# A change to a kernel

A Trainium2 kernel in Tile. Each change is traced through the code before it is run; then its result is given, and at the end why.

## The inputs

From the reference program:

~~~python
D_MODEL = 1024
BATCH = 1
SEQ = 512
DEPTH = 2
SSD_EXPAND = 2
SSD_INNER = SSD_EXPAND * D_MODEL
SSD_HEAD_DIM = 64
SSD_HEADS = SSD_INNER // SSD_HEAD_DIM
SSD_GROUPS = 4
SSD_STATE = 128
SSD_CONV = 5
SSD_CHUNK = 128
SSD_CONV_CH = SSD_INNER + 2 * SSD_GROUPS * SSD_STATE
DIFF_HEAD_DIM = 64
DIFF_HEADS = D_MODEL // (2 * DIFF_HEAD_DIM)
DIFF_WIDTH = DIFF_HEADS * 2 * DIFF_HEAD_DIM
Q_BLOCK = 128
ROPE_THETA = 10000.0
MEM_TOKENS = 256
CROSS_HEADS = 4
CROSS_HEAD_DIM = D_MODEL // CROSS_HEADS
CROSS_WIDTH = CROSS_HEADS * CROSS_HEAD_DIM
N_BRANCH = 3
IN_COLS = (SSD_INNER + SSD_CONV_CH + 2 * SSD_HEADS + 4 * DIFF_WIDTH
           + 2 * CROSS_WIDTH + N_BRANCH * D_MODEL)
DEEPNORM_ALPHA = (2 * DEPTH) ** 0.25
DEEPNORM_BETA = (8 * DEPTH) ** -0.25
NORM_EPS = 1e-5
kernel_name = 'hybrid_ssd_diffattn_memxattn_deepnorm'
~~~

The reference program's inputs, by name, type and shape:

~~~text
x: float32 [1, 512, 1024]
mem: float32 [1, 256, 1024]
positions: int32 [1, 512]
w_in: float32 [2, 1024, 14400]
conv_w: float32 [2, 5, 3072]
conv_b: float32 [2, 3072]
dt_bias: float32 [2, 2, 32]
a_log: float32 [2, 2, 32]
d_skip: float32 [2, 32]
ssd_norm_w: float32 [2, 2048]
diff_lam: float32 [2, 4, 64]
diff_norm_w: float32 [2, 128]
w_mem_kv: float32 [2, 1024, 2048]
w_br_ssd: float32 [2, 2048, 1024]
w_br_diff: float32 [2, 1024, 1024]
w_br_cross: float32 [2, 1024, 1024]
gate_b: float32 [2, 3, 1024]
w_out: float32 [2, 1024, 1024]
ln_g: float32 [2, 1024]
ln_b: float32 [2, 1024]
~~~

## The kernel

This version passes the check below.

~~~python
import math
from contextlib import ExitStack
import numpy as np
import concourse.bass as bass
import concourse.bacc as bacc
import concourse.tile as tile
from concourse import mybir
from concourse.bass_utils import run_bass_kernel_spmd
F32 = mybir.dt.float32
F32R = mybir.dt.float32r
I32 = mybir.dt.int32
AF = mybir.ActivationFunctionType
ALU = mybir.AluOpType
AX = mybir.AxisListType
PSUM = bass.MemoryType.PSUM
DRAM = bass.MemoryType.DRAM
P = 128
S = 512
D = 1024
KC = D // P
NL = 2
M = 256
EPS = 1e-5
ALPHA = (2 * NL) ** 0.25
NH = 32
UZ, UXS, UB, UC, UQ, UK, UV, UDG, UCQ, UCG, UGL = 0, 16, 32, 36, 40, 48, 56, 64, 72, 80, 88
UMK, UMV, UBS, UBD, UBC, UO, NU = 112, 120, 128, 144, 152, 160, 168
PCW, PCB, PNW, PGB, PDN, PLG, PLB, PDS, NP_ = 0, 120, 144, 160, 184, 185, 193, 201, 217
CID, CTF, CTB, CON, CINV, CSG, NCST = 0, 128, 256, 384, 512, 513, 514
def bc(ap, shape):
    return ap.broadcast_to(shape)
class Net:
    def __init__(self, ctx, tc, a, out):
        self.tc, self.nc, self.a, self.out = tc, tc.nc, a, out
        self.plan = []
        E = ctx.enter_context
        pool = tc.tile_pool
        self.cp = E(pool(name="cp", bufs=1))
        self.wp = E(pool(name="wp", bufs=2))
        self.xp = E(pool(name="xp", bufs=1))
        self.dp = E(pool(name="dp", bufs=2, space=DRAM))
        self.pj = E(pool(name="pj", bufs=3, space=PSUM))
        self.pm = E(pool(name="pm", bufs=3, space=PSUM))
        self.pt = E(pool(name="pt", bufs=2, space=PSUM))
        self.n = 0
    def t(self, pool, shape, tag, dt=F32, bufs=None):
        self.n += 1
        kw = {} if bufs is None else {"bufs": bufs}
        return pool.tile(shape, dt, tag=tag, name=f"{tag}_{self.n}", **kw)
    def bank(self, pool, tag):
        return self.t(pool, [P, 512], tag)
    def tt(self, out, a, b, op, eng=None):
        (eng or self.nc.vector).tensor_tensor(out=out, in0=a, in1=b, op=op)
    def stt(self, out, a, s, b, op0, op1):
        self.nc.vector.scalar_tensor_tensor(out=out, in0=a, scalar=s, in1=b, op0=op0, op1=op1)
    def ts(self, out, a, s1, op0, s2=None, op1=None, eng=None):
        kw = {} if op1 is None else {"op1": op1}
        (eng or self.nc.vector).tensor_scalar(out=out, in0=a, scalar1=s1, scalar2=s2, op0=op0, **kw)
    def act(self, out, a, f=AF.Copy, **kw):
        self.nc.scalar.activation(out=out, in_=a, func=f, **kw)
    def split(self, h, l, x):
        self.act(h, x)
        self.tt(l, x, h, ALU.subtract)
    def mm(self, out, a, b, first=True, last=True):
        self.nc.tensor.matmul(out=out, lhsT=a, rhs=b, start=first, stop=last)
    def mm3(self, out, ah, al, bh, bl, first, last):
        self.mm(out, al, bh, first, False)
        self.mm(out, ah, bl, False, False)
        self.mm(out, ah, bh, False, last)
    def tr(self, out, x):
        self.nc.tensor.transpose(out=out, in_=x, identity=self.ident)
    def rsqrt(self, pool, x, n):
        y = self.t(pool, [P, n], "rs_y")
        u = self.t(pool, [P, n], "rs_u")
        q = self.t(pool, [P, n], "rs_q")
        self.ts(q.bitcast(I32), x.bitcast(I32), 1, ALU.logical_shift_right)
        self.ts(y.bitcast(I32), q.bitcast(I32), -1.0, ALU.mult, float(0x5F3759DF), ALU.add)
        self.ts(u, x, -0.5, ALU.mult)
        for _ in range(4):
            self.tt(q, y, y, ALU.mult)
            self.tt(q, q, u, ALU.mult)
            self.stt(y, q, 1.5, y, ALU.add, ALU.mult)
        return y
    def T(self, fn, unit=None):
        self.plan.append((unit, fn))
    def emit(self, look_raw=3, look=2):
        units = [u for u, _ in self.plan if u is not None]
        raws, done, k = {}, {}, 0
        def ahead(upto_raw, upto):
            for i in range(len(raws), min(upto_raw, len(units))):
                r = self.t(self.wp, [P, 1024], "wr", bufs=3)
                self.nc.sync.dma_start(out=r, in_=self.a["wu"][units[i][0], units[i][1]])
                raws[i] = r
            for i in range(len(done), min(upto, len(units))):
                h = self.t(self.wp, [P, 1024], "wh", F32R, bufs=3)
                l = self.t(self.wp, [P, 1024], "wl", F32R, bufs=3)
                self.split(h, l, raws[i])
                done[i] = (h, l)
        for u, fn in self.plan:
            ahead(k + look_raw + (u is not None), k + look + (u is not None))
            if u is None:
                fn()
            else:
                fn(*done[k])
                k += 1
    def proj(self, wh, wl, rh=None, rl=None, n=512):
        rh, rl = (self.xh, self.xl) if rh is None else (rh, rl)
        ps = self.bank(self.pj, "pj")
        for k in range(KC):
            c = slice(k * P, (k + 1) * P)
            self.mm3(ps[:, :n], wh[:, c], wl[:, c], rh[:, k, :], rl[:, k, :], k == 0, k == KC - 1)
        return ps[:, :n]
    def setup(self):
        nc, a = self.nc, self.a
        cst = self.t(self.cp, [P, NCST], "cst")
        nc.sync.dma_start(out=cst, in_=a["cst"])
        self.ident = cst[:, CID:CID + P]
        self.tf = cst[:, CTF:CTF + P]
        self.tb = cst[:, CTB:CTB + P]
        self.ones = cst[:, CON:CON + P]
        self.cos = self.t(self.cp, [P, S], "cos")
        self.sin = self.t(self.cp, [P, S], "sin")
        self.xh = self.t(self.xp, [P, KC, S], "xh", F32R)
        self.xl = self.t(self.xp, [P, KC, S], "xl", F32R)
        with self.tc.tile_pool(name="s0", bufs=1, reuse_waits="tile") as sp:
            for k in range(KC):
                x0 = self.t(sp, [P, S], "x0", bufs=3)
                nc.sync.dma_start(out=x0, in_=a["xT"][:, k, :])
                self.split(self.xh[:, k, :], self.xl[:, k, :], x0)
            self.rope_tables(sp, cst)
    def rope_tables(self, sp, cst):
        nc = self.nc
        MAGIC = 1.5 * 2.0 ** 23
        pi = self.t(sp, [P, S], "pi", I32)
        nc.sync.dma_start(out=pi, in_=self.a["pos"].broadcast_to([P, S]))
        T = lambda nm: self.t(sp, [P, S], nm)
        ang, m, m1, r, k, tot = T("ang"), T("m"), T("m1"), T("r"), T("k"), T("tot")
        nc.vector.tensor_copy(out=ang, in_=pi)
        self.ts(ang, ang, cst[:, CINV:CINV + 1], ALU.mult)
        def bits(v, n):
            f, e = math.frexp(v)
            return math.ldexp(round(f * 2 ** n), e - n)
        tau = 2.0 * math.pi
        tau_lo = 2.4492935982947064e-16
        t1 = bits(tau, 12)
        t2 = bits(tau - t1, 12)
        t3 = tau - t1 - t2 + tau_lo
        def rnd(o, x, s):
            self.ts(o, x, s, ALU.mult, MAGIC, ALU.add)
            self.ts(o, o, MAGIC, ALU.subtract)
        def wrap(x):
            rnd(k, x, 1.0 / tau)
            for part in (t1, t2, t3):
                self.stt(x, k, -part, x, ALU.mult, ALU.add)
        rnd(m, ang, 1.0 / 4096.0)
        self.stt(tot, m, -4096.0, ang, ALU.mult, ALU.add)
        wrap(tot)
        rnd(m1, m, 1.0 / 1024.0)
        self.stt(m, m1, -1024.0, m, ALU.mult, ALU.add)
        for mult, e in ((m, 12), (m1, 22)):
            c = math.remainder(2.0 ** e, tau)
            c -= tau_lo * round((2.0 ** e - c) / tau)
            c1 = bits(c, 12)
            c2 = bits(c - c1, 12)
            c3 = c - c1 - c2
            self.ts(r, mult, c1, ALU.mult)
            wrap(r)
            for part in (c2, c3):
                self.stt(r, mult, part, r, ALU.mult, ALU.add)
            self.tt(tot, tot, r, ALU.add)
        wrap(tot)
        lim = 3.1415925
        self.ts(r, tot, 0.5, ALU.mult)
        self.ts(tot, tot, lim, ALU.min, -lim, ALU.max)
        self.act(self.sin, tot, AF.Sin)
        self.ts(self.sin, self.sin, cst[:, CSG:CSG + 1], ALU.mult)
        self.act(r, r, AF.Sin)
        self.tt(r, r, r, ALU.mult)
        self.ts(self.cos, r, -2.0, ALU.mult, 1.0, ALU.add)
    def layer_params(self, l):
        nc, a = self.nc, self.a
        pr = self.t(self.cp, [P, NP_], "pr", bufs=2)
        nc.sync.dma_start(out=pr, in_=a["pk"][l])
        self.par = pr
        self.hgb = self.t(self.cp, [P, 24], "hgb", bufs=2)
        self.ts(self.hgb, pr[:, PGB:PGB + 24], 0.5, ALU.mult)
        self.hcw = self.t(self.cp, [P, 144], "hcw", bufs=2)
        self.ts(self.hcw, pr[:, PCW:PCW + 144], 0.5, ALU.mult)
    def mem_kv(self, l):
        def load():
            self.mp_ctx = ExitStack()
            mp = self.mp = self.mp_ctx.enter_context(self.tc.tile_pool(name="memp", bufs=2, reuse_waits="tile"))
            self.mh = self.t(mp, [P, KC, M], "mh", F32R, bufs=1)
            self.ml = self.t(mp, [P, KC, M], "ml", F32R, bufs=1)
            for k in range(0, KC, 2):
                m0 = self.t(mp, [P, 2, M], "m0")
                self.nc.sync.dma_start(out=m0, in_=self.a["memT"][:, k:k + 2, :])
                self.split(self.mh[:, k:k + 2, :], self.ml[:, k:k + 2, :], m0)
            self.dk = self.t(self.dp, [2, KC, P, M], "dmk")
            self.dv = self.t(self.dp, [2, KC, P, M], "dmv")
        def key(j):
            def f(wh, wl):
                ps = self.proj(wh, wl, self.mh, self.ml, M)
                o = self.t(self.mp, [P, 2, M], "mo", F32R, bufs=3)
                self.split(o[:, 0, :], o[:, 1, :], ps)
                for i in range(2):
                    self.nc.sync.dma_start(out=self.dk[i, j], in_=o[:, i, :].bitcast(F32))
            return f
        def val(j):
            def f(wh, wl):
                ps = self.proj(wh, wl, self.mh, self.ml, M)
                v = self.t(self.mp, [P, M], "mv")
                self.act(v, ps)
                pt = self.bank(self.pt, "pt")
                for i in range(2):
                    self.tr(pt[:, i * P:(i + 1) * P], v[:, i * P:(i + 1) * P])
                o = self.t(self.mp, [P, 2, M], "mo", F32R, bufs=3)
                self.split(o[:, 0, :], o[:, 1, :], pt[:, :M])
                for i in range(2):
                    self.nc.sync.dma_start(out=self.dv[i, j], in_=o[:, i, :].bitcast(F32))
            return f
        self.T(load)
        for j in range(KC):
            self.T(key(j), (l, UMK + j))
        for j in range(KC):
            self.T(val(j), (l, UMV + j))
        self.T(lambda: self.mp_ctx.close())
    def dt_tables(self, l):
        nc, a, sp = self.nc, self.a, self.xp
        tp_ctx = ExitStack()
        tp = tp_ctx.enter_context(self.tc.tile_pool(name="dtp", bufs=1, reuse_waits="tile"))
        w = self.t(tp, [P, KC, 64], "wdt")
        nc.sync.dma_start(out=w, in_=a["wdt"][l])
        wh = self.t(tp, [P, KC, 64], "wdth", F32R)
        wl = self.t(tp, [P, KC, 64], "wdtl", F32R)
        self.split(wh, wl, w)
        al = self.t(tp, [P, 64], "al")
        nc.sync.dma_start(out=al, in_=a["alog"][l:l + 1].broadcast_to([P, 64]))
        db = self.t(tp, [P, 64], "db")
        nc.sync.dma_start(out=db, in_=a["dtb"][l:l + 1].broadcast_to([P, 64]))
        self.act(al, al, AF.Exp)
        N = 256
        ps = self.bank(self.pj, "pj")
        for c in range(4):
            q = slice(c * P, (c + 1) * P)
            o = ps[:, c * 64:(c + 1) * 64]
            for k in range(KC):
                self.mm3(o, self.xh[:, k, q], self.xl[:, k, q], wh[:, k, :], wl[:, k, :], k == 0, k == KC - 1)
        x = self.t(tp, [P, 4, 64], "dx")
        self.tt(x, ps[:, :N].rearrange("p (c h) -> p c h", c=4), bc(db[:, None, :], [P, 4, 64]), ALU.add)
        e = self.t(tp, [P, 4, 64], "de")
        z = self.t(tp, [P, 4, 64], "dz")
        z2 = self.t(tp, [P, 4, 64], "dz2")
        self.act(e, x, AF.Abs)
        self.act(e, e, AF.Exp, scale=-1.0)
        self.ts(z, e, 2.0, ALU.add)
        nc.vector.reciprocal(out=z, in_=z)
        self.tt(z, z, e, ALU.mult)
        self.tt(z2, z, z, ALU.mult)
        self.ts(e, z2, 2.0 / 17.0, ALU.mult)
        for i in range(15, 1, -2):
            self.stt(e, e, 2.0 / i, z2, ALU.add, ALU.mult)
        self.stt(z, e, 2.0, z, ALU.add, ALU.mult)
        dt = self.dt = self.t(sp, [P, 4, 64], "dt")
        self.stt(dt, x, 0.0, z, ALU.max, ALU.add)
        da = self.t(tp, [P, 4, 64], "da")
        self.stt(da, dt, -1.0, bc(al[:, None, :], [P, 4, 64]), ALU.mult, ALU.mult)
        cum = self.cum = self.t(sp, [P, 4, 64], "cum")
        wst = self.wst = self.t(sp, [P, 4, 64], "wst")
        dtot = self.dtot = self.t(sp, [P, 4, 64], "dtot")
        pc = self.bank(self.pm, "pm")
        pv = pc.rearrange("p (d c h) -> p d c h", d=4, c=4)
        for d, tri in ((0, self.tf), (1, self.tb)):
            self.mm(pv[:, d], tri, da[:, :, d * 32:(d + 1) * 32])
            self.act(cum[:, :, d * 32:(d + 1) * 32], pv[:, d])
        for d in range(2):
            self.mm(pv[:, 2 + d], self.ones, da[:, :, d * 32:(d + 1) * 32])
            ds_ = slice(d * 32, (d + 1) * 32)
            self.tt(wst[:, :, ds_], pv[:, 2 + d], cum[:, :, ds_], ALU.subtract)
            self.act(dtot[:, :, ds_], pv[:, 2 + d], AF.Exp)
        self.act(wst, wst, AF.Exp)
        self.tt(wst, wst, dt, ALU.mult)
        pt = self.bank(self.pt, "pt")
        for c in range(4):
            self.tr(pt[:64, c * P:(c + 1) * P], cum[:, c, :])
        cT = self.t(tp, [64, 2, S], "cT")
        self.act(cT[:, 0, :], pt[:64, :])
        self.act(cT[:, 1, :], pt[:64, :], AF.Exp)
        self.dab = self.t(self.dp, [64, S], "dab")
        self.deb = self.t(self.dp, [64, S], "deb")
        nc.sync.dma_start(out=self.dab, in_=cT[:, 0, :])
        nc.sync.dma_start(out=self.deb, in_=cT[:, 1, :])
        tp_ctx.close()
    def conv(self, ps, ci, out):
        sp = self.sp
        xi = self.t(sp, [P, S + 4], "xi", bufs=2)
        self.nc.gpsimd.memset(xi[:, 0:2], 0.0)
        self.nc.gpsimd.memset(xi[:, S + 2:S + 4], 0.0)
        self.act(xi[:, 2:S + 2], ps)
        acc = self.t(sp, [P, S], "acc", bufs=2)
        th = self.t(sp, [P, S], "th", bufs=2)
        cw = lambda j: self.hcw[:, ci * 5 + j:ci * 5 + j + 1]
        self.act(acc, ps, AF.Identity, scale=cw(2), bias=self.hcw[:, 120 + ci:121 + ci])
        for j in (0, 1, 3, 4):
            self.stt(acc, xi[:, j:j + S], cw(j), acc, ALU.mult, ALU.add)
        self.act(th, acc, AF.Tanh)
        self.stt(out, th, 1.0, acc, ALU.add, ALU.mult)
    def ssd(self, l):
        nc = self.nc
        def begin():
            self.layer_params(l)
            self.br = self.t(self.xp, [P, KC, S], "mrg")
            self.dt_tables(l)
            self.sp_ctx = ExitStack()
            sp = self.sp = self.sp_ctx.enter_context(self.tc.tile_pool(name="ssdp", bufs=1, reuse_waits="tile"))
            self.sqa = self.t(sp, [P, S], "sqa")
            nc.gpsimd.memset(self.sqa, 0.0)
        def bpart(g):
            def f(wh, wl):
                self.bC = self.t(self.sp, [P, S], "bC")
                self.conv(self.proj(wh, wl), 16 + g, self.bC)
                pt = self.bank(self.pt, "pt")
                for c in range(4):
                    self.tr(pt[:, c * P:(c + 1) * P], self.bC[:, c * P:(c + 1) * P])
                self.bT = self.t(self.sp, [P, S], "bT")
                self.act(self.bT, pt)
            return f
        def cpart(g):
            def f(wh, wl):
                self.cC = self.t(self.sp, [P, S], "cC")
                self.conv(self.proj(wh, wl), 20 + g, self.cC)
                pg = self.bank(self.pm, "pm")
                for c in range(4):
                    q = slice(c * P, (c + 1) * P)
                    self.mm(pg[:, q], self.bC[:, q], self.cC[:, q])
                self.gl = self.t(self.sp, [P, 4, P], "gl")
                self.gu = self.t(self.sp, [P, 4, P], "gu")
                pv = pg.rearrange("p (c q) -> p c q", c=4)
                self.tt(self.gl, pv, bc(self.tf[:, None, :], [P, 4, P]), ALU.mult)
                self.tt(self.gu, pv, bc(self.tb[:, None, :], [P, 4, P]), ALU.mult)
                self.xsC = self.t(self.sp, [P, 4, S], "xsC")
                self.xsT = self.t(self.sp, [P, 4, S], "xsT")
            return f
        def xpart(g, b):
            def f(wh, wl):
                xc = self.xsC[:, b, :]
                self.conv(self.proj(wh, wl), 4 * g + b, xc)
                pt = self.bank(self.pt, "pt")
                for c in range(4):
                    self.tr(pt[:, c * P:(c + 1) * P], xc[:, c * P:(c + 1) * P])
                self.act(self.xsT[:, :, b * P:(b + 1) * P], pt.rearrange("p (c e) -> p c e", c=4))
            return f
        def states(g):
            def f():
                sp = self.sp
                self.prev = {}
                for d, order in ((0, (0, 1, 2)), (1, (3, 2, 1))):
                    hs = slice(d * 32 + g * 8, d * 32 + g * 8 + 8)
                    old = None
                    for c in order:
                        xw = self.t(sp, [P, 8, 64], "xw", bufs=2)
                        self.tt(xw, self.xsT[:, c, :].rearrange("p (h e) -> p h e", h=8),
                                bc(self.wst[:, c, hs, None], [P, 8, 64]), ALU.mult, nc.gpsimd)
                        ps = self.bank(self.pm, "pm")
                        self.mm(ps, self.bT[:, c * P:(c + 1) * P], xw)
                        pv = self.t(sp, [P, 8, 64], f"prev{d}{c}")
                        psv = ps.rearrange("p (h e) -> p h e", h=8)
                        if old is None:
                            self.act(pv, psv)
                        else:
                            self.tt(pv, old, bc(self.dtot[:, c, hs, None], [P, 8, 64]), ALU.mult)
                            self.tt(pv, pv, psv, ALU.add)
                        old = pv
                        self.prev[d, c + 1 if d == 0 else c - 1] = pv.rearrange("p h e -> p (h e)")
            return f
        def zpart(g, b):
            def f(wh, wl):
                ps = self.proj(wh, wl)
                th = self.t(self.sp, [P, S], "th", bufs=2)
                self.act(th, ps, AF.Tanh, scale=0.5)
                self.sz = self.t(self.sp, [P, S], "sz", bufs=2)
                self.stt(self.sz, th, 1.0, ps, ALU.add, ALU.mult)
            return f
        def ypart(g, b):
            def f():
                sp = self.sp
                if b == 0:
                    self.yh = self.t(sp, [P, 4, S], "yh", F32R)
                    self.yl = self.t(sp, [P, 4, S], "yl", F32R)
                eb = self.t(sp, [P, 2, S], "eb", bufs=2)
                for hh in range(2):
                    h = g * 8 + 2 * b + hh
                    src = self.deb.rearrange("(d h) q -> h d q", d=2)[h:h + 1]
                    nc.sync.dma_start(out=eb[hh * 64:(hh + 1) * 64], in_=src.broadcast_to([64, 2, S]))
                for d, cs in ((0, (1, 2, 3)), (1, (0, 1, 2))):
                    ps = self.bank(self.pm, "pm")
                    for c in cs:
                        q = slice(c * P, (c + 1) * P)
                        self.mm(ps[:, q], self.prev[d, c][:, b * P:(b + 1) * P], self.cC[:, q])
                    q = slice(cs[0] * P, (cs[2] + 1) * P)
                    self.tt(eb[:, d, q], ps[:, q], eb[:, d, q], ALU.mult)
                py = self.bank(self.pm, "pm")
                for hh in range(2):
                    h = g * 8 + 2 * b + hh
                    ab = self.t(sp, [P, 2, 4, P], "ab", bufs=2)
                    src = self.dab.rearrange("(d h) q -> h d q", d=2)[h:h + 1]
                    nc.sync.dma_start(out=ab.rearrange("p d c q -> p d (c q)"), in_=src.broadcast_to([P, 2, S]))
                    k = [bc(self.cum[:, :, 32 * d + h:32 * d + h + 1], [P, 4, P]) for d in range(2)]
                    dt = [bc(self.dt[:, :, 32 * d + h:32 * d + h + 1], [P, 4, P]) for d in range(2)]
                    self.tt(ab[:, 0], ab[:, 0], k[0], ALU.subtract, nc.gpsimd)
                    self.tt(ab[:, 1], ab[:, 1], k[1], ALU.subtract)
                    self.tt(ab[:, 0], ab[:, 0], ab[:, 1], ALU.min)
                    self.act(ab[:, 0], ab[:, 0], AF.Exp)
                    c1 = self.t(sp, [P, 4, P], "c1", bufs=2)
                    c2 = self.t(sp, [P, 4, P], "c2", bufs=1)
                    self.tt(c1, self.gl, dt[0], ALU.mult, nc.gpsimd)
                    self.tt(c2, self.gu, dt[1], ALU.mult)
                    self.tt(c1, c1, c2, ALU.add)
                    self.tt(c1, c1, ab[:, 0], ALU.mult)
                    for c in range(4):
                        e = slice(b * P + hh * 64, b * P + hh * 64 + 64)
                        self.mm(py[hh * 64:(hh + 1) * 64, c * P:(c + 1) * P], self.xsT[:, c, e], c1[:, c, :])
                y = self.t(sp, [P, S], "y", bufs=2)
                self.stt(y, self.xsC[:, b, :], self.par[:, PDS + 4 * g + b:PDS + 4 * g + b + 1], py, ALU.mult, ALU.add)
                self.tt(y[:, P:], y[:, P:], eb[:, 0, P:], ALU.add)
                self.tt(y[:, :3 * P], y[:, :3 * P], eb[:, 1, :3 * P], ALU.add)
                self.tt(y, y, self.sz, ALU.mult)
                nw = self.par[:, PNW + 4 * g + b:PNW + 4 * g + b + 1]
                self.act(self.yh[:, b, :], y, scale=nw)
                self.stt(self.yl[:, b, :], y, nw, self.yh[:, b, :], ALU.mult, ALU.subtract)
                sq = self.t(sp, [P, S], "sq", bufs=1)
                self.act(sq, y, AF.Square)
                self.tt(self.sqa, self.sqa, sq, ALU.add, nc.gpsimd)
            return f
        def wpart(g, u):
            def f(wh, wl):
                yh, yl = self.yhl[g]
                for i in range(2):
                    ps = self.bank(self.pj, "pj")
                    for k in range(4):
                        c = slice(k * 256 + i * P, k * 256 + (i + 1) * P)
                        self.mm3(ps, wh[:, c], wl[:, c], yh[:, k, :], yl[:, k, :], k == 0, k == 3)
                    o = self.br[:, 2 * u + i, :]
                    if g == 0:
                        self.act(o, ps)
                    else:
                        self.tt(o, o, ps, ALU.add)
            return f
        def keep(g):
            def f():
                self.yhl = {g: (self.yh, self.yl)}
            return f
        def norm():
            sp = self.sp
            pt = self.bank(self.pt, "pt")
            for c in range(4):
                self.mm(pt[:, c:c + 1], self.sqa[:, c * P:(c + 1) * P], self.ones[:, 0:1])
            ms = self.t(sp, [P, 4], "ms")
            self.ts(ms, pt[:, 0:4], 1.0 / 2048.0, ALU.mult, 4.0 * EPS, ALU.add)
            r = self.rsqrt(sp, ms, 4)
            pr = self.bank(self.pm, "pm")
            for c in range(4):
                self.mm(pr[:, c * P:(c + 1) * P], bc(r[:, c:c + 1], [P, P]), self.ident)
            self.rB = self.t(sp, [P, S], "acc", bufs=2)
            self.act(self.rB, pr)
        def gpart(j):
            def f(wh, wl):
                t = self.gate(self.sp, wh, wl, 0, j, "th")
                o = self.br[:, j, :]
                self.stt(t, t, 1.0, self.rB, ALU.add, ALU.mult)
                self.tt(o, o, t, ALU.mult)
            return f
        def close():
            self.mrg = self.br
            self.sp_ctx.close()
        self.T(begin)
        for g in range(4):
            jobs = [(bpart(g), (l, UB + g)), (cpart(g), (l, UC + g))]
            jobs += [(xpart(g, b), (l, UXS + 4 * g + b)) for b in range(4)]
            for i, (fn, u) in enumerate(jobs):
                self.T(fn, u)
                if g and i < 4:
                    self.T(wpart(g - 1, i), (l, UBS + 4 * (g - 1) + i))
            self.T(states(g))
            for b in range(4):
                self.T(zpart(g, b), (l, UZ + 4 * g + b))
                self.T(ypart(g, b))
            self.T(keep(g))
        for u in range(4):
            self.T(wpart(3, u), (l, UBS + 12 + u))
        self.T(norm)
        for j in range(KC):
            self.T(gpart(j), (l, UGL + j))
        self.T(close)
    def gate(self, pool, wh, wl, i, j, tag, bufs=2):
        ps = self.proj(wh, wl)
        t = self.t(pool, [P, S], tag, bufs=bufs)
        self.act(t, ps, AF.Tanh, scale=0.5, bias=self.hgb[:, 8 * i + j:8 * i + j + 1])
        return t
    def branch_out(self, l, pool, i, ub, y, tag):
        st = {}
        def g(j):
            def f(wh, wl):
                st[j] = self.gate(pool(), wh, wl, i, j, tag)
            return f
        def b(j):
            def f(wh, wl):
                yh, yl = y()
                ps = self.proj(wh, wl, yh, yl)
                t = st.pop(j)
                self.stt(t, t, 1.0, ps, ALU.add, ALU.mult)
                o = self.mrg[:, j, :]
                self.tt(o, o, t, ALU.add)
            return f
        self.T(g(0), (l, UGL + 8 * i))
        for j in range(KC):
            self.T(b(j), (l, ub + j))
            if j + 1 < KC:
                self.T(g(j + 1), (l, UGL + 8 * i + j + 1))
    def cross(self, l):
        nc = self.nc
        def begin():
            self.cp_ctx = ExitStack()
            cp = self.crp = self.cp_ctx.enter_context(self.tc.tile_pool(name="crossp", bufs=2, reuse_waits="tile"))
            self.mk = self.t(cp, [P, 2, KC, M], "mk", F32R, bufs=1)
            self.mv = self.t(cp, [P, 2, KC, M], "mvv", F32R, bufs=1)
            for i in range(2):
                nc.sync.dma_start(out=self.mk[:, i].bitcast(F32), in_=self.dk[i].rearrange("j p m -> p j m"))
                nc.sync.dma_start(out=self.mv[:, i].bitcast(F32), in_=self.dv[i].rearrange("j p m -> p j m"))
            self.cy = [self.t(cp, [P, KC, S], f"cy{i}", F32R, bufs=1) for i in range(2)]
        def qpart(h, i):
            def f(wh, wl):
                if i == 0:
                    self.cq = self.t(self.crp, [P, 2, 2, S], "cq", F32R)
                ps = self.proj(wh, wl)
                self.split(self.cq[:, 0, i, :], self.cq[:, 1, i, :], ps)
            return f
        def att(h):
            def f():
                cp = self.crp
                cq = self.cq
                self.cw = self.t(cp, [P, 2, 2, S], "cw", F32R)
                for qp in range(2):
                    ps = self.bank(self.pm, "pm")
                    for i in range(2):
                        q = slice((2 * qp + i) * P, (2 * qp + i + 1) * P)
                        for k in range(2):
                            self.mm3(ps[:, i * M:(i + 1) * M], cq[:, 0, k, q], cq[:, 1, k, q],
                                     self.mk[:, 0, 2 * h + k, :], self.mk[:, 1, 2 * h + k, :], k == 0, k == 1)
                    mx = self.t(cp, [P, 2], "cmx")
                    sm = self.t(cp, [P, 2], "csm")
                    psv = ps.rearrange("p (i m) -> p i m", i=2)
                    nc.vector.reduce_max(out=mx, in_=psv, axis=AX.X)
                    self.ts(mx, mx, -1.0 / 16.0, ALU.mult)
                    p = self.t(cp, [P, 2, M], "cpp")
                    for i in range(2):
                        self.act(p[:, i, :], psv[:, i, :], AF.Exp, scale=1.0 / 16.0, bias=mx[:, i:i + 1],
                                 accum_out=sm[:, i:i + 1])
                    nc.vector.reciprocal(out=sm, in_=sm)
                    for i in range(2):
                        self.ts(p[:, i, :], p[:, i, :], sm[:, i:i + 1], ALU.mult, 0.5, ALU.mult)
                    pt = self.bank(self.pt, "pt")
                    for k in range(2):
                        for i in range(2):
                            self.tr(pt[:, (2 * k + i) * P:(2 * k + i + 1) * P], p[:, i, k * P:(k + 1) * P])
                    q = slice(2 * qp * P, 2 * (qp + 1) * P)
                    self.split(self.cw[:, 0, :, q], self.cw[:, 1, :, q], pt.rearrange("p (k q) -> p k q", k=2))
            return f
        def opart(h, i):
            def f(wh, wl):
                cp = self.crp
                j = 2 * h + i
                ps = self.proj(wh, wl)
                th = self.t(cp, [P, S], "cth")
                self.act(th, ps, AF.Tanh, scale=0.5)
                self.stt(th, th, 1.0, ps, ALU.add, ALU.mult)
                po = self.bank(self.pm, "pm")
                for k in range(2):
                    e = slice(k * P, (k + 1) * P)
                    self.mm3(po, self.mv[:, 0, j, e], self.mv[:, 1, j, e], self.cw[:, 0, k, :], self.cw[:, 1, k, :],
                             k == 0, k == 1)
                self.tt(th, th, po, ALU.mult)
                self.split(self.cy[0][:, j, :], self.cy[1][:, j, :], th)
            return f
        self.T(begin)
        for h in range(4):
            for i in range(2):
                self.T(qpart(h, i), (l, UCQ + 2 * h + i))
            self.T(att(h))
            for i in range(2):
                self.T(opart(h, i), (l, UCG + 2 * h + i))
        self.branch_out(l, lambda: self.crp, 2, UBC, lambda: self.cy, "cth")
        self.T(lambda: self.cp_ctx.close())
    def diff(self, l):
        nc = self.nc
        lam0 = 0.8 - 0.6 * math.exp(-0.3 * l)
        def begin():
            self.df_ctx = ExitStack()
            fp = self.fp = self.df_ctx.enter_context(self.tc.tile_pool(name="diffp", bufs=2, reuse_waits="tile"))
            lq = self.t(fp, [P, 4, 64], "lq", bufs=1)
            nc.sync.dma_start(out=lq, in_=self.a["lam"][l:l + 1].broadcast_to([P, 4, 64]))
            lp = self.t(fp, [P, 2, 64], "lp", bufs=1)
            lv = lq.rearrange("p (i j) e -> p i j e", j=2)
            self.tt(lp, lv[:, :, 0, :], lv[:, :, 1, :], ALU.mult)
            ls = self.t(fp, [P, 2], "ls", bufs=1)
            nc.vector.reduce_sum(out=ls, in_=lp, axis=AX.X)
            self.act(ls, ls, AF.Exp)
            self.nlam = self.t(fp, [P, 1], "nlam", bufs=1)
            self.tt(self.nlam, ls[:, 1:2], ls[:, 0:1], ALU.subtract)
            self.ts(self.nlam, self.nlam, -lam0, ALU.add)
            self.dnw = self.t(fp, [P, 1], "dnw", bufs=1)
            self.ts(self.dnw, self.par[:, PDN:PDN + 1], 0.5 * (1.0 - lam0), ALU.mult)
            self.dy = [self.t(fp, [P, KC, S], f"dy{i}", F32R, bufs=1) for i in range(2)]
            self.qk = {}
        def rope(h, nm):
            def f(wh, wl):
                fp = self.fp
                ps = self.proj(wh, wl)
                x = self.t(fp, [P, S], "rx")
                self.act(x, ps)
                sw = self.t(fp, [P, S], "rsw")
                for i in range(4):
                    nc.sync.dma_start(out=sw[32 * i:32 * i + 32], in_=x[32 * (i ^ 1):32 * (i ^ 1) + 32])
                o = self.t(fp, [P, S], "ro" + nm)
                self.tt(o, ps, self.cos, ALU.mult)
                self.tt(sw, sw, self.sin, ALU.mult, nc.gpsimd)
                self.tt(o, o, sw, ALU.add)
                self.qk[nm] = o
            return f
        def vpart(h):
            def f(wh, wl):
                fp = self.fp
                ps = self.proj(wh, wl)
                x = self.t(fp, [P, S], "rx")
                self.act(x, ps)
                pt = self.bank(self.pt, "pt")
                for c in range(4):
                    self.tr(pt[:, c * P:(c + 1) * P], x[:, c * P:(c + 1) * P])
                self.v = [self.t(fp, [P, S], f"v{i}", F32R) for i in range(2)]
                self.split(self.v[0], self.v[1], pt)
            return f
        def gpart(h):
            def f(wh, wl):
                fp = self.fp
                ps = self.proj(wh, wl)
                th = self.t(fp, [P, S], "fth")
                self.act(th, ps, AF.Tanh, scale=0.5)
                self.sdg = self.t(fp, [P, S], "sdg")
                self.stt(self.sdg, th, 1.0, ps, ALU.add, ALU.mult)
            return f
        def att(h):
            def f():
                fp = self.fp
                q, k = self.qk["q"], self.qk["k"]
                wT = [self.t(fp, [P, 4, S], f"wT{i}", F32R) for i in range(2)]
                for qc in range(4):
                    qs = slice(qc * P, (qc + 1) * P)
                    mx = self.t(fp, [P, 2], "fmx")
                    sm = self.t(fp, [P, 2], "fsm")
                    pp = self.t(fp, [P, 2, S], "fpp")
                    for c in range(2):
                        ps = self.bank(self.pm, "pm")
                        self.mm(ps, q[64 * c:64 * c + 64, qs], k[64 * c:64 * c + 64, :])
                        nc.vector.reduce_max(out=mx[:, c:c + 1], in_=ps, axis=AX.X)
                        self.ts(mx[:, c:c + 1], mx[:, c:c + 1], -0.125, ALU.mult)
                        self.act(pp[:, c, :], ps, AF.Exp, scale=0.125, bias=mx[:, c:c + 1], accum_out=sm[:, c:c + 1])
                    nc.vector.reciprocal(out=sm, in_=sm)
                    self.tt(sm[:, 1:2], sm[:, 1:2], self.nlam, ALU.mult)
                    self.ts(pp[:, 0, :], pp[:, 0, :], sm[:, 0:1], ALU.mult)
                    self.stt(pp[:, 0, :], pp[:, 1, :], sm[:, 1:2], pp[:, 0, :], ALU.mult, ALU.add)
                    pt = self.bank(self.pt, "pt")
                    for kc in range(4):
                        self.tr(pt[:, kc * P:(kc + 1) * P], pp[:, 0, kc * P:(kc + 1) * P])
                    self.split(wT[0][:, :, qs], wT[1][:, :, qs], pt.rearrange("p (k q) -> p k q", k=4))
                po = self.bank(self.pm, "pm")
                for kc in range(4):
                    e = slice(kc * P, (kc + 1) * P)
                    self.mm3(po, self.v[0][:, e], self.v[1][:, e], wT[0][:, kc, :], wT[1][:, kc, :], kc == 0, kc == 3)
                sq = self.t(fp, [P, S], "fth")
                self.act(sq, po, AF.Square)
                y = self.sdg
                self.stt(y, po, self.dnw, self.sdg, ALU.mult, ALU.mult)
                pt = self.bank(self.pt, "pt")
                for c in range(4):
                    self.mm(pt[:, c:c + 1], sq[:, c * P:(c + 1) * P], self.ones[:, 0:1])
                ms = self.t(fp, [P, 4], "fms")
                self.ts(ms, pt[:, 0:4], 1.0 / 128.0, ALU.mult, EPS, ALU.add)
                r = self.rsqrt(fp, ms, 4)
                pr = self.bank(self.pm, "pm")
                for c in range(4):
                    self.mm(pr[:, c * P:(c + 1) * P], bc(r[:, c:c + 1], [P, P]), self.ident)
                self.tt(y, y, pr, ALU.mult)
                self.split(self.dy[0][:, h, :], self.dy[1][:, h, :], y)
            return f
        self.T(begin)
        for h in range(8):
            self.T(rope(h, "q"), (l, UQ + h))
            self.T(rope(h, "k"), (l, UK + h))
            self.T(vpart(h), (l, UV + h))
            self.T(gpart(h), (l, UDG + h))
            self.T(att(h))
        self.branch_out(l, lambda: self.fp, 1, UBD, lambda: self.dy, "rx")
        self.T(lambda: self.df_ctx.close())
    def wout(self, l):
        nc = self.nc
        last = l == NL - 1
        def begin():
            self.op_ctx = ExitStack()
            op = self.op = self.op_ctx.enter_context(self.tc.tile_pool(name="outp", bufs=2, reuse_waits="tile"))
            self.rT = self.t(op, [P, 4, D], "rT", bufs=1)
            mh = self.t(op, [P, KC, S], "mgh", F32R, bufs=1)
            ml = self.t(op, [P, KC, S], "mgl", F32R, bufs=1)
            self.mg = (mh, ml)
            for j in range(KC):
                self.split(mh[:, j, :], ml[:, j, :], self.mrg[:, j, :])
            if last:
                self.gb = self.t(op, [P, 2, D], "gb", bufs=1)
                nc.sync.dma_start(out=self.gb, in_=self.a["lngb"][l:l + 1].broadcast_to([P, 2, D]))
        def part(j):
            def f(wh, wl):
                ps = self.proj(wh, wl, *self.mg)
                r = self.t(self.op, [P, S], "rC")
                self.ts(r, self.xl[:, j, :].bitcast(F32), ALPHA, ALU.mult)
                self.stt(r, self.xh[:, j, :].bitcast(F32), ALPHA, r, ALU.mult, ALU.add)
                self.stt(r, ps, 0.5, r, ALU.mult, ALU.add)
                pt = self.bank(self.pt, "pt")
                for c in range(4):
                    self.tr(pt[:, c * P:(c + 1) * P], r[:, c * P:(c + 1) * P])
                self.act(self.rT[:, :, j * P:(j + 1) * P], pt.rearrange("p (c e) -> p c e", c=4))
            return f
        def norm():
            op = self.op
            st = self.t(op, [P, 4, 2, 6], "bst", bufs=1)
            mv = self.t(op, [P, 4, 2], "bmv", bufs=1)
            ve = self.t(op, [P, 4], "bve", bufs=1)
            for c in range(4):
                for i in range(2):
                    nc.vector.bn_stats(out=st[:, c, i, :], in_=self.rT[:, c, i * 512:(i + 1) * 512])
                nc.vector.bn_aggr(out=mv[:, c, :], in_=st[:, c])
            self.ts(ve, mv[:, :, 1], EPS, ALU.add)
            r = self.rsqrt(op, ve, 4)
            for c in range(4):
                self.ts(self.rT[:, c, :], self.rT[:, c, :], mv[:, c, 0:1], ALU.subtract, r[:, c:c + 1], ALU.mult)
                if last:
                    self.tt(self.rT[:, c, :], self.rT[:, c, :], self.gb[:, 0, :], ALU.mult)
                    self.tt(self.rT[:, c, :], self.rT[:, c, :], self.gb[:, 1, :], ALU.add)
                    nc.sync.dma_start(out=self.out[c * P:(c + 1) * P, :], in_=self.rT[:, c, :])
            if not last:
                for j in range(KC):
                    pt = self.bank(self.pt, "pt")
                    for c in range(4):
                        self.tr(pt[:, c * P:(c + 1) * P], self.rT[:, c, j * P:(j + 1) * P])
                    x = self.t(op, [P, S], "rC")
                    self.act(x, pt, AF.Identity, scale=self.par[:, PLG + j:PLG + j + 1],
                             bias=self.par[:, PLB + j:PLB + j + 1])
                    self.split(self.xh[:, j, :], self.xl[:, j, :], x)
            self.op_ctx.close()
        self.T(begin)
        for j in range(KC):
            self.T(part(j), (l, UO + j))
        return norm
    def build(self):
        self.setup()
        self.mem_kv(0)
        for l in range(NL):
            self.ssd(l)
            self.cross(l)
            self.diff(l)
            norm = self.wout(l)
            if l + 1 < NL:
                self.mem_kv(l + 1)
            self.T(norm)
        self.emit()
def pack(x, mem, positions, w_in, conv_w, conv_b, dt_bias, a_log, d_skip, ssd_norm_w, diff_lam, diff_norm_w,
         w_mem_kv, w_br_ssd, w_br_diff, w_br_cross, gate_b, w_out, ln_g, ln_b):
    A = np.ascontiguousarray
    def units(w):
        return w.reshape(KC, P, -1, P).transpose(2, 1, 0, 3).reshape(-1, P, 1024)
    wu = []
    for l in range(NL):
        bs = w_br_ssd[l].reshape(4, 4, P, 4, 256).transpose(0, 3, 2, 1, 4).reshape(16, P, 1024)
        wu.append(np.concatenate([
            units(np.concatenate([w_in[l][:, :5120], w_in[l][:, 5184:]], axis=1)),
            units(w_mem_kv[l]), bs, units(w_br_diff[l]), units(w_br_cross[l]), units(w_out[l])]))
    chan = lambda v: v.reshape(-1, P).T
    pk = []
    for l in range(NL):
        pk.append(np.concatenate([
            conv_w[l].reshape(5, 24, P).transpose(2, 1, 0).reshape(P, 120),
            chan(conv_b[l]), chan(ssd_norm_w[l]), chan(gate_b[l]), chan(diff_norm_w[l]),
            chan(ln_g[l]), chan(ln_b[l]), chan(np.repeat(d_skip[l], 64))], axis=1))
    ar = np.arange(P)
    inv = np.float32(1.0) / (10000.0 ** (np.arange(0, 64, 2) / 64)).astype(np.float32)
    cst = np.zeros((P, NCST), np.float32)
    cst[:, CID:CID + P] = np.eye(P)
    cst[:, CTF:CTF + P] = ar[:, None] <= ar[None, :]
    cst[:, CTB:CTB + P] = ar[:, None] >= ar[None, :]
    cst[:, CON:CON + P] = 1.0
    cst[:, CINV] = inv[ar % 32]
    cst[:, CSG] = np.where(ar % 64 < 32, -1.0, 1.0)
    return {
        "xT": A(x[0].T.reshape(KC, P, S).transpose(1, 0, 2)),
        "memT": A(mem[0].T.reshape(KC, P, M).transpose(1, 0, 2)),
        "pos": A(positions),
        "wu": A(np.stack(wu)),
        "wdt": A(w_in[:, :, 5120:5184].reshape(NL, KC, P, 64).transpose(0, 2, 1, 3)),
        "pk": A(np.stack(pk)),
        "alog": A(a_log.reshape(NL, 64)),
        "dtb": A(dt_bias.reshape(NL, 64)),
        "lam": A(diff_lam),
        "lngb": A(np.stack([ln_g, ln_b], axis=1)),
        "cst": cst,
    }
def kernel(**inputs):
    arrays = pack(**{k: np.asarray(v) for k, v in inputs.items()})
    nc = bacc.Bacc("TRN2", target_bir_lowering=False, num_devices=1)
    a = {k: nc.dram_tensor(k, v.shape, mybir.dt.from_np(v.dtype), kind="ExternalInput").ap()
         for k, v in arrays.items()}
    out = nc.dram_tensor("out", (S, D), F32, kind="ExternalOutput").ap()
    with tile.TileContext(nc) as tc:
        with ExitStack() as ctx:
            Net(ctx, tc, a, out).build()
    r = run_bass_kernel_spmd(nc, [arrays], core_ids=[0])
    return r.results[0]["out"].reshape(1, S, D)
~~~

## The check

Each version is built for the chip and then run in the instruction-level simulator with its race detector on. The run must end, and the outputs must be finite and agree with the reference within bounds. A version can fail by a data race, a semaphore race, a deadlock, NaN or inf, wrong values, a read of memory that it has not written, or a refusal by the build. The simulator fills memory that was never written with NaN and refuses most reads of bytes that still belong to an earlier tile. Tile gives a tile its slot at its first write; tiles of one tag take their slots in the order in which the code first writes them, while other ready work may be reordered; a deadlock over slots is found when the kernel is built. The race detector takes semaphore waits and drains, with what follows from them, as order. Queue order serves between TensorE's matmuls and transposes, except in the row-tile case below; on another engine it does not order a compute instruction's write after an earlier compute instruction's read, whatever the distance. It also counts as data races, when nothing orders them, two engines on one PSUM bank and 32-partition quadrant, reads included; two matmuls from different row tiles of one tiling mode into one bank and quadrant; and two Pool instructions in which different Q7 cores both read or both write the same 16 partitions, the cores being counted from each operand's start partition. A wait on an engine's compute instruction covers its earlier compute instructions. Most reads of SBUF or PSUM bytes last written under another tensor's name are refused, padding included.

## Change 1, to the kernel above

~~~diff
--- before.py
+++ after.py
@@ -227,16 +227,21 @@
         self.T(lambda: self.mp_ctx.close())
     def dt_tables(self, l):
         nc, a, sp = self.nc, self.a, self.xp
-        tp_ctx = ExitStack()
-        tp = tp_ctx.enter_context(self.tc.tile_pool(name="dtp", bufs=1, reuse_waits="tile"))
-        w = self.t(tp, [P, KC, 64], "wdt")
+        scr = self.t(self.sp, [P, 4 * S], "yh")
+        scw = self.t(self.sp, [P, 4 * S], "yl", F32R)
+        at = [0]
+        def take(n, c=None):
+            o = scr[:, at[0]:at[0] + n]
+            at[0] += n
+            return o if c is None else o.rearrange("p (c h) -> p c h", c=c)
+        w = take(KC * 64, KC)
         nc.sync.dma_start(out=w, in_=a["wdt"][l])
-        wh = self.t(tp, [P, KC, 64], "wdth", F32R)
-        wl = self.t(tp, [P, KC, 64], "wdtl", F32R)
+        wh = scw[:, :KC * 64].rearrange("p (k h) -> p k h", k=KC)
+        wl = scw[:, KC * 64:2 * KC * 64].rearrange("p (k h) -> p k h", k=KC)
         self.split(wh, wl, w)
-        al = self.t(tp, [P, 64], "al")
+        al = take(64)
         nc.sync.dma_start(out=al, in_=a["alog"][l:l + 1].broadcast_to([P, 64]))
-        db = self.t(tp, [P, 64], "db")
+        db = take(64)
         nc.sync.dma_start(out=db, in_=a["dtb"][l:l + 1].broadcast_to([P, 64]))
         self.act(al, al, AF.Exp)
         N = 256
@@ -246,11 +251,11 @@
             o = ps[:, c * 64:(c + 1) * 64]
             for k in range(KC):
                 self.mm3(o, self.xh[:, k, q], self.xl[:, k, q], wh[:, k, :], wl[:, k, :], k == 0, k == KC - 1)
-        x = self.t(tp, [P, 4, 64], "dx")
+        x = take(256, 4)
         self.tt(x, ps[:, :N].rearrange("p (c h) -> p c h", c=4), bc(db[:, None, :], [P, 4, 64]), ALU.add)
-        e = self.t(tp, [P, 4, 64], "de")
-        z = self.t(tp, [P, 4, 64], "dz")
-        z2 = self.t(tp, [P, 4, 64], "dz2")
+        e = take(256, 4)
+        z = take(256, 4)
+        z2 = take(256, 4)
         self.act(e, x, AF.Abs)
         self.act(e, e, AF.Exp, scale=-1.0)
         self.ts(z, e, 2.0, ALU.add)
@@ -263,7 +268,7 @@
         self.stt(z, e, 2.0, z, ALU.add, ALU.mult)
         dt = self.dt = self.t(sp, [P, 4, 64], "dt")
         self.stt(dt, x, 0.0, z, ALU.max, ALU.add)
-        da = self.t(tp, [P, 4, 64], "da")
+        da = take(256, 4)
         self.stt(da, dt, -1.0, bc(al[:, None, :], [P, 4, 64]), ALU.mult, ALU.mult)
         cum = self.cum = self.t(sp, [P, 4, 64], "cum")
         wst = self.wst = self.t(sp, [P, 4, 64], "wst")
@@ -280,29 +285,29 @@
             self.act(dtot[:, :, ds_], pv[:, 2 + d], AF.Exp)
         self.act(wst, wst, AF.Exp)
         self.tt(wst, wst, dt, ALU.mult)
+        bi = self.bias = self.t(sp, [P, 4, 64], "bias")
+        self.ts(bi, dt, 1e-37, ALU.max)
+        self.act(bi, bi, AF.Ln)
+        self.tt(bi, bi, cum, ALU.subtract)
         pt = self.bank(self.pt, "pt")
         for c in range(4):
             self.tr(pt[:64, c * P:(c + 1) * P], cum[:, c, :])
-        cT = self.t(tp, [64, 2, S], "cT")
+        cT = self.t(self.sp, [64, 2, S], "eb", bufs=2)
         self.act(cT[:, 0, :], pt[:64, :])
         self.act(cT[:, 1, :], pt[:64, :], AF.Exp)
         self.dab = self.t(self.dp, [64, S], "dab")
         self.deb = self.t(self.dp, [64, S], "deb")
         nc.sync.dma_start(out=self.dab, in_=cT[:, 0, :])
         nc.sync.dma_start(out=self.deb, in_=cT[:, 1, :])
-        tp_ctx.close()
     def conv(self, ps, ci, out):
         sp = self.sp
-        xi = self.t(sp, [P, S + 4], "xi", bufs=2)
-        self.nc.gpsimd.memset(xi[:, 0:2], 0.0)
-        self.nc.gpsimd.memset(xi[:, S + 2:S + 4], 0.0)
-        self.act(xi[:, 2:S + 2], ps)
         acc = self.t(sp, [P, S], "acc", bufs=2)
         th = self.t(sp, [P, S], "th", bufs=2)
         cw = lambda j: self.hcw[:, ci * 5 + j:ci * 5 + j + 1]
         self.act(acc, ps, AF.Identity, scale=cw(2), bias=self.hcw[:, 120 + ci:121 + ci])
-        for j in (0, 1, 3, 4):
-            self.stt(acc, xi[:, j:j + S], cw(j), acc, ALU.mult, ALU.add)
+        for j in (-2, -1, 1, 2):
+            o, i = slice(max(0, -j), S - max(0, j)), slice(max(0, j), S - max(0, -j))
+            self.stt(acc[:, o], ps[:, i], cw(2 + j), acc[:, o], ALU.mult, ALU.add)
         self.act(th, acc, AF.Tanh)
         self.stt(out, th, 1.0, acc, ALU.add, ALU.mult)
     def ssd(self, l):
@@ -310,11 +315,11 @@
         def begin():
             self.layer_params(l)
             self.br = self.t(self.xp, [P, KC, S], "mrg")
-            self.dt_tables(l)
             self.sp_ctx = ExitStack()
             sp = self.sp = self.sp_ctx.enter_context(self.tc.tile_pool(name="ssdp", bufs=1, reuse_waits="tile"))
             self.sqa = self.t(sp, [P, S], "sqa")
             nc.gpsimd.memset(self.sqa, 0.0)
+            self.dt_tables(l)
         def bpart(g):
             def f(wh, wl):
                 self.bC = self.t(self.sp, [P, S], "bC")
@@ -405,21 +410,16 @@
                     ab = self.t(sp, [P, 2, 4, P], "ab", bufs=2)
                     src = self.dab.rearrange("(d h) q -> h d q", d=2)[h:h + 1]
                     nc.sync.dma_start(out=ab.rearrange("p d c q -> p d (c q)"), in_=src.broadcast_to([P, 2, S]))
-                    k = [bc(self.cum[:, :, 32 * d + h:32 * d + h + 1], [P, 4, P]) for d in range(2)]
-                    dt = [bc(self.dt[:, :, 32 * d + h:32 * d + h + 1], [P, 4, P]) for d in range(2)]
-                    self.tt(ab[:, 0], ab[:, 0], k[0], ALU.subtract, nc.gpsimd)
-                    self.tt(ab[:, 1], ab[:, 1], k[1], ALU.subtract)
-                    self.tt(ab[:, 0], ab[:, 0], ab[:, 1], ALU.min)
-                    self.act(ab[:, 0], ab[:, 0], AF.Exp)
-                    c1 = self.t(sp, [P, 4, P], "c1", bufs=2)
-                    c2 = self.t(sp, [P, 4, P], "c2", bufs=1)
-                    self.tt(c1, self.gl, dt[0], ALU.mult, nc.gpsimd)
-                    self.tt(c2, self.gu, dt[1], ALU.mult)
-                    self.tt(c1, c1, c2, ALU.add)
-                    self.tt(c1, c1, ab[:, 0], ALU.mult)
+                    for d, mask in ((0, self.gl), (1, self.gu)):
+                        for c in range(4):
+                            j = 32 * d + h
+                            self.act(ab[:, d, c, :], ab[:, d, c, :], AF.Exp, bias=self.bias[:, c, j:j + 1])
+                        self.stt(ab[:, d], ab[:, d], 3e38, mask, ALU.min, ALU.mult)
+                    m = self.t(sp, [P, 4, P], "m", bufs=2)
+                    self.tt(m, ab[:, 0], ab[:, 1], ALU.add)
                     for c in range(4):
                         e = slice(b * P + hh * 64, b * P + hh * 64 + 64)
-                        self.mm(py[hh * 64:(hh + 1) * 64, c * P:(c + 1) * P], self.xsT[:, c, e], c1[:, c, :])
+                        self.mm(py[hh * 64:(hh + 1) * 64, c * P:(c + 1) * P], self.xsT[:, c, e], m[:, c, :])
                 y = self.t(sp, [P, S], "y", bufs=2)
                 self.stt(y, self.xsC[:, b, :], self.par[:, PDS + 4 * g + b:PDS + 4 * g + b + 1], py, ALU.mult, ALU.add)
                 self.tt(y[:, P:], y[:, P:], eb[:, 0, P:], ALU.add)
~~~

### Trace

1. The hunks in order.
 - `dt_tables` scratch: pool `dtp` goes. `scr` ([P, 2048] F32, tag "yh") and `scw` ([P, 2048] F32R, tag "yl") come from `ssdp`, and `take` cuts pieces from `scr`.
 - `x`, `e`, `z`, `z2`, `da` become pieces of `scr`.
 - New tile `bias` in `xp`: max, Ln, subtract `cum`. `cT` moves to tag "eb".
 - `conv`: `xi` and its memsets go; four `stt` read PSUM `ps` with clipped slices.
 - `begin`: `dt_tables` runs after `ssdp` opens.
 - `ypart`: two masked Exp products replace the min form. Tags "c1", "c2" go and "m" (2 slots) arrives.

2. Does `take` stay inside `scr`? Offsets: `w` 0..511, `al` 512..575, `db` 576..639, `x` 640..895, `e` 896..1151, `z` 1152..1407, `z2` 1408..1663, `da` 1664..1919. The end is 1920, and 2048 are present. In `scw`, `wh` has columns 0..511 and `wl` 512..1023. The pieces are disjoint. Views `(c h)` with c=8 give [P,8,64], and with c=4 give [P,4,64], matching the DMA source and the operands.

3. Is each piece written before it is read? `w`, `al`, `db` come by DMA. `x` is written by the `tt` from PSUM, `e` by Abs, `z` by `self.ts(z, e, 2.0, ALU.add)`, `z2` by the square, `da` by `stt`. All are written under `scr`'s name. The 128 leftover columns are never read.

4. Could reuse of "yh"/"yl" stall? Both have one slot. `scr` is last read by the matmuls on `da`, `scw` by the dt matmuls. The first `yh` is written in `ypart(0, 0)`, later in code. No instruction that finishes with `scr` needs a `yh` write, so the slot wait is acyclic. The 8192 bytes per partition match the later [P,4,S] tile, and the `yh` reads cover only what `ypart` wrote for b = 0..3.

5. `cT` is [64,2,S] in tag "eb", 4096 bytes per partition, the same as [P,2,S]. Its two DMAs to `dab` and `deb` read 64 partitions, all written by the two activations. The later `eb` tile is filled by two DMAs on partitions 0..63 and 64..127 before use. Two slots: `cT` takes one, the first `eb` the other, and the third user waits on `cT`'s DMA reads only, which depend on nothing later.

6. Does `self.sp` exist when `dt_tables` runs? `begin` sets it before the call. Inside, the local `sp` is `self.xp`, so `bias`, like `dt` and `cum`, outlives the scratch. In layer 1 the single `bias` slot waits for layer 0's last Exp, which is earlier in the code.

7. Space: `bias` adds 1024 bytes to `xp` beneath every later pool, and `diffp` is the largest. Rounding small tiles up to 128 bytes, `cp` is 2176+4096+1792+256+1280 = 9600. `wp` is 36864. `xp` is 3·16384 + 5·1024 = 54272. `diffp`: lq and lp 1536, dy 32768, rx and rsw 8192, roq and rok 8192, v 8192, fth and sdg 8192, wT 32768, fpp 8192, fifteen small slots 1920, giving 109952. The total is 210688. The Trainium skill's SBUF page leaves about 208 KiB after the scratch, about 212,800 bytes, so about 2,100 bytes remain. `crossp` is near 104 KiB and is smaller. `ssdp` shrinks by `xi` and "c2", and "m" equals the old "c1".

8. Convolution indices. j=-2: o = 2..511, i = 0..509, weight `cw(0)`. j=-1: o = 1..511, i = 0..510, `cw(1)`. j=1: o = 0..510, i = 1..511, `cw(3)`. j=2: o = 0..509, i = 2..511, `cw(4)`. The old form read `xi[t+j]`, which is ps[t+j-2] with zeros outside. The new pairs are i = o + j, and the omitted ends are those zeros. `acc` is wholly written by the Identity first, so no unwritten column is read.

9. Are the operands legal? Each `stt` has one PSUM tensor (`ps`), SBUF `acc` and an SBUF pointer scalar. The skill's PSUM page permits one PSUM tensor input on VectorE. ScalarE and VectorE now both read the bank, yet the first `stt` needs `acc` from the Identity that does the only ScalarE read, so those two accesses are ordered by data; the matmul that refills it writes another "pj" tile and waits for the slot. The slot is held longer, but nothing in `conv` needs another "pj" bank.

10. Does the new product equal the old? `bias` = ln(max(dt, 1e-37)) − cum_k. ACTIVATE gives exp(cum_q + bias) = dt_k·exp(cum_q − cum_k). Index j = 32d+h picks the same column as before, and c the chunk. For h=0, d=1, c=3: `bias[:, 3, 32:33]` goes with `ab[:, 1, 3, :]`, filled from row 32 of `dab`, columns 384..511. The old form took the min of the two differences, which on k<q is the forward one, on k>q the backward one, and 0 on the diagonal. Masks `gl` and `gu` select the same terms, with both on the diagonal. The values agree apart from rounding; Ln adds an error of the order that cum already carries.

11. What happens off the mask? For k>q forward, cum_q − cum_k is positive, and if it passes about 88, Exp gives inf. Would inf·0 give NaN? `ALU.min` with 3e38 comes before the multiply, 3e38 is below the fp32 maximum, and `gl` is 0 there, so the product is 0. On the mask the exponent is at most ln(dt), so the clamp never bites. The overflow itself can sit in `ab` between two instructions; whether the check objects to such a transient is not shown, and neither is the size of dt·A. The stated demand is on finite outputs, and those stay finite. The Ln input is at least 1e-37, a normal number, so no −inf arises.

12. Ordering in `ypart`: the Exps write `ab` slices after the broadcast DMA, each `stt` reads its four, `m` reads both halves, and the matmuls read `m`. All are tile accesses, which Tile tracks with semaphores. Removing two Pool instructions leaves one Pool accumulation on `sqa`, whose memset in `begin` still precedes it. `py`'s column-tile halves and full 128-row contraction are untouched.

13. Forecast: no certain fault appears. The riskiest new access is the possibly infinite Exp result in `ab`, closed by `self.stt(ab[:, d], ab[:, d], 3e38, mask, ALU.min, ALU.mult)`. Next is the 1 KiB of growth, which fits with about 2,100 bytes left. A pass is expected; an objection to a transient inf is the main remaining doubt.

Verdict before the run: it passes the check (chance of passing: 77 in 100).

### Result

The version produced NaN or inf.

~~~text
NonfiniteError: dt.float32@ab_229_1365_set:[[1024, 128], [1, 128]]_acted has 63 nonfinite elements, 0.384521484375%
~~~

## Trying a fix

Step 11 found this overflow: 63 of the 16,384 elements that one Exp wrote into a 128-column slice of `ab_229` are nonfinite, and the check refuses them there. `ALU.min` with 3e38 comes too late; the exponent must be bounded before Exp, here after `bias` is added.

~~~diff
--- before.py
+++ after.py
@@ -414,6 +414,7 @@
                         for c in range(4):
                             j = 32 * d + h
-                            self.act(ab[:, d, c, :], ab[:, d, c, :], AF.Exp, bias=self.bias[:, c, j:j + 1])
-                        self.stt(ab[:, d], ab[:, d], 3e38, mask, ALU.min, ALU.mult)
+                            self.ts(ab[:, d, c, :], ab[:, d, c, :], self.bias[:, c, j:j + 1], ALU.add, 80.0, ALU.min)
+                        self.act(ab[:, d], ab[:, d], AF.Exp)
+                        self.tt(ab[:, d], ab[:, d], mask, ALU.mult)
                     m = self.t(sp, [P, 4, P], "m", bufs=2)
                     self.tt(m, ab[:, 0], ab[:, 1], ALU.add)
~~~

Every Exp input is now at most 80, so the result stays near 5.5e34, and the zero mask removes the clamped terms. On the mask the exponent is at most ln(dt), far below 80, so values hold. No tile is added and the scalar forms already occur in `cross`. The remaining risk is a fault after the first nonfinite write, such as a race in the scratch or convolution lines; none is seen. Chance of passing: 88 in 100.

The patched version passed the check.

The run confirms that bounding the exponent cures the overflow: no inf is produced in `ab`, and the added order is only what the data requires. It does not test 80 against other bounds, and the patched version was not run on a chip. "Every Exp input is now at most 80" holds only for the Exp on `ab`. The patch gives up adding `bias` inside the ACTIVATE; VectorE now adds it.

## Why change 1 failed

The check's text lists NaN or inf as a failure without limiting it to the outputs, and the message shows the rule applied to what a single instruction writes. Before the change, the min of the two differences stood ahead of the Exp and kept its input at or below 0.

On a chip (not run) the code's arithmetic gives min(inf, 3e38) = 3e38, times a mask of 0, so 0: only the checker likely objects.

The trace in hindsight. Step 11 saw that the overflow "can sit in `ab` between two instructions" and left open whether the check objects, but then leaned on "The stated demand is on finite outputs, and those stay finite". The check's own list of failures has no such limit. Step 13 kept the doubt, yet called the access closed by the later `stt`.

What the printed code showed: the kernel before the change ran `self.tt(ab[:, 0], ab[:, 0], ab[:, 1], ALU.min)` ahead of its Exp, and the diff removed that line. The 3e38 clamp is itself a sign that overflow was expected. The input magnitudes are not printed, so the count in the message could not be derived, but the absence of a bound on the exponent could be read.

Steps 7, 8 and 10, on space, convolution indices and the equality of the product, hold.

To carry over. When a change moves a min or mask from before an Exp to after it, bound the exponent over every element the Exp writes, masked ones included, because this check rejects an inf at the Exp that produces it.
